# A change to a kernel

A Trainium2 kernel in Tile. Each change is traced through the code before it is run; then its result is given, and at the end why.

## The inputs

From the reference program:

~~~python
D_MODEL = 1024
BATCH = 1
SEQ = 1024
DEPTH = 1
DEC_BATCH = 8
DEC_SEQ = 1
PAST_LEN = 2048
PAGE_SIZE = 128
HEAD_DIM = 64
HEADS_PER_GROUP = 4
ATTN_GROUPS = ((128, 1), (512, 4), (2048, 16))
N_ATTN_GROUPS = len(ATTN_GROUPS)
ATTN_WIDTH = N_ATTN_GROUPS * HEADS_PER_GROUP * HEAD_DIM
ATTN_OUT_WIDTH = HEADS_PER_GROUP * HEAD_DIM
SSM_CH_PER_GROUP = 16
SSM_STATE = 64
SSM_WIDTH = D_MODEL // 2
SSM_GROUPS = SSM_WIDTH // SSM_CH_PER_GROUP
D_FF = 2816
DT_MIN = 0.01
DT_MAX = 0.1
RMS_EPS = 1e-6
Q_BLOCK = 128
COL_Q = SSM_WIDTH
COL_K = COL_Q + ATTN_WIDTH
COL_V = COL_K + ATTN_WIDTH
COL_GATE_SSM = COL_V + ATTN_WIDTH
COL_GATE_ATTN = COL_GATE_SSM + D_MODEL
IN_WIDTH = COL_GATE_ATTN + D_MODEL
kernel_name = "gated_s5_dilated_attn_macaron_step"
~~~

The reference program's inputs, by name, type and shape:

~~~text
x_prompt: float32 [1, 1024, 1024]
x_sample: float32 [8, 1, 1024]
cache_kv_w128: float32 [1, 8, 128, 2, 4, 64]
cache_kv_w512: float32 [1, 8, 512, 2, 4, 64]
cache_kv_w2048: float32 [1, 8, 2048, 2, 4, 64]
state_ssm_re: float32 [1, 8, 32, 64]
state_ssm_im: float32 [1, 8, 32, 64]
g_ffn1: float32 [1, 1024]
w1_gate: float32 [1, 1024, 2816]
w1_up: float32 [1, 1024, 2816]
w1_down: float32 [1, 2816, 1024]
g_mix: float32 [1, 1024]
w_in: float32 [1, 1024, 4864]
g_q: float32 [1, 3, 64]
g_k: float32 [1, 3, 64]
ssm_a_re: float32 [1, 32, 64]
ssm_a_im: float32 [1, 32, 64]
ssm_log_dt: float32 [1, 32]
ssm_b_re: float32 [1, 32, 64, 16]
ssm_b_im: float32 [1, 32, 64, 16]
ssm_c_re: float32 [1, 32, 16, 64]
ssm_c_im: float32 [1, 32, 16, 64]
ssm_d: float32 [1, 512]
w_glu: float32 [1, 512, 512]
b_glu: float32 [1, 512]
w_ssm_proj: float32 [1, 512, 1024]
w_attn_proj: float32 [1, 256, 1024]
w_o: float32 [1, 1024, 1024]
g_ffn2: float32 [1, 1024]
w2_gate: float32 [1, 1024, 2816]
w2_up: float32 [1, 1024, 2816]
w2_down: float32 [1, 2816, 1024]
~~~

## The kernel

This version passes the check below. Parts that the changes do not touch are left out, as marked.

~~~python
import math
from contextlib import ExitStack
import numpy as np
import concourse.bass as bass
import concourse.tile as tile
from concourse import mybir
F32 = mybir.dt.float32
F32R = mybir.dt.float32r
I32 = mybir.dt.int32
AF = mybir.ActivationFunctionType
ALU = mybir.AluOpType
PSUM = bass.MemoryType.PSUM
D = 1024
KT = 8
NT = 1032
CH = 344
NCH = 3
DFF = 2816
NF = DFF // 128
EPS = 1e-6
NEG = -1e30
MAGIC = 12582912.0
WIN = (128, 512, 2048)
DIL = (1, 4, 16)
SB = 4
INS = ['x_prompt', 'x_sample', 'cache_kv_w128', 'cache_kv_w512', 'cache_kv_w2048', 'state_ssm_re', 'state_ssm_im',
       'g_ffn1', 'w1_gate', 'w1_up', 'w1_down', 'g_mix', 'w_in', 'g_q', 'g_k', 'ssm_a_re', 'ssm_a_im', 'ssm_log_dt',
       'ssm_b_re', 'ssm_b_im', 'ssm_c_re', 'ssm_c_im', 'ssm_d', 'w_glu', 'b_glu', 'w_ssm_proj', 'w_attn_proj', 'w_o',
       'g_ffn2', 'w2_gate', 'w2_up', 'w2_down']
OUTS = [(1, 1024, 1024), (8, 1, 1024), (1, 1, 128, 2, 4, 64), (1, 1, 512, 2, 4, 64), (1, 1, 1024, 2, 4, 64),
        (1, 1, 32, 64), (1, 1, 32, 64), (1, 8, 128, 2, 4, 64), (1, 8, 512, 2, 4, 64), (1, 8, 2048, 2, 4, 64),
        (1, 8, 32, 64), (1, 8, 32, 64)]
def st(a, d, n):
    return slice(a, a + d * (n - 1) + 1, d)
class Step:
    def __init__(s, tc, ins, outs):
        s.tc, s.nc, s.i, s.o = tc, tc.nc, ins, outs
        s.n = 0
    def consts(s):
        nc = s.nc
        ip = s.cst.tile([128, 128], I32, name="ip")
        nc.gpsimd.iota(ip, pattern=[[1, 128]], base=0, channel_multiplier=-1)
        s.ident = s.cst.tile([128, 128], F32, name="ident")
        nc.vector.tensor_scalar(s.ident, ip, 0.0, None, op0=ALU.is_equal)
        s.ones = s.cst.tile([128, 128], F32, name="ones")
        nc.vector.memset(s.ones, 1.0)
        s.bones = s.cst.tile([128, 128], F32, name="bones")
        nc.vector.memset(s.bones, 0.0)
        for h in range(2):
            nc.vector.memset(s.bones[64 * h:64 * h + 64, 64 * h:64 * h + 64], 1.0)
        s.eps = s.cst.tile([128, 1], F32, name="eps")
        nc.vector.memset(s.eps, EPS)
        s.gains = s.cst.tile([128, 3, KT], F32, name="gains")
        for z, nm in enumerate(('g_ffn1', 'g_mix', 'g_ffn2')):
            nc.scalar.dma_start(s.gains[:, z], s.i[nm].rearrange("o (k p) -> p (o k)", p=128))
        nc.vector.tensor_scalar(s.gains, s.gains, -0.5, None, op0=ALU.mult)
        s.gqk = s.cst.tile([128, 2, 3], F32, name="gqk")
        for z, nm in enumerate(('g_q', 'g_k')):
            for h in range(2):
                nc.scalar.dma_start(s.gqk[64 * h:64 * h + 64, z], s.i[nm].rearrange("o g d -> d (o g)"))
        nc.vector.tensor_scalar(s.gqk, s.gqk, -0.5, None, op0=ALU.mult)
        s.bglu = s.cst.tile([128, 4], F32, name="bglu")
        nc.scalar.dma_start(s.bglu, s.i['b_glu'].rearrange("o (m p) -> p (o m)", p=128))
        nc.vector.tensor_scalar(s.bglu, s.bglu, 0.5, None, op0=ALU.mult)
    def tables(s, name):
        s.tc.keep_in_program_order(s.nc.scalar.preload_act_table_set(name))
    def rsq(s, pool, p, scale, n=CH):
        nc = s.nc
        v = pool.tile([128, CH], F32, name="rv", bufs=2)
        nc.vector.tensor_scalar(v[:, :n], p, scale, EPS, op0=ALU.mult, op1=ALU.add)
        r0 = pool.tile([128, CH], F32, name="r0", bufs=2)
        nc.scalar.activation(r0[:, :n], p, AF.Ln, scale=scale, bias=s.eps)
        nc.scalar.activation(r0[:, :n], r0[:, :n], AF.Exp, scale=-0.5)
        nc.vector.tensor_mul(v[:, :n], v[:, :n], r0[:, :n])
        nc.vector.tensor_mul(v[:, :n], v[:, :n], r0[:, :n])
        nc.vector.scalar_tensor_tensor(v[:, :n], v[:, :n], 3.0, r0[:, :n], op0=ALU.subtract, op1=ALU.mult)
        return v
    def norm(s, pool, c, z, xT, ah, al):
        nc = s.nc
        s.tables("natural_log_exp_and_others")
        ss = pool.tile([128, CH], F32, name="ss", bufs=1)
        for k in range(KT):
            if k == 0:
                nc.scalar.activation(ss, xT[c][:, k], AF.Square)
            else:
                sq = pool.tile([128, CH], F32, name="sq", bufs=2)
                nc.scalar.activation(sq, xT[c][:, k], AF.Square)
                nc.vector.tensor_add(ss, ss, sq)
        p = s.pt.tile([128, 512], F32, name="pT")
        nc.tensor.matmul(p[:, :CH], s.ones, ss, start=True, stop=True)
        r = s.rsq(pool, p[:, :CH], 1.0 / D)
        for k in range(KT):
            xn = pool.tile([128, CH], F32, name="xn", bufs=2)
            nc.vector.scalar_tensor_tensor(xn, xT[c][:, k], s.gains[:, z, k:k + 1], r, op0=ALU.mult, op1=ALU.mult)
            nc.scalar.copy(ah[c][:, k], xn)
            nc.vector.tensor_sub(al[c][:, k], xn, ah[c][:, k])
    def loadw(s, src, k=KT):
        nc = s.nc
        raw = s.wp.tile([128, KT, 128], F32, name="raw", bufs=2)
        nc.sync.dma_start(raw[:, :k], src)
        s.shift()
        h = s.wp.tile([128, KT, 128], F32R, name="wh", bufs=4)
        l = s.wp.tile([128, KT, 128], F32R, name="wl", bufs=4)
        nc.scalar.copy(h[:, :k], raw[:, :k])
        nc.vector.tensor_sub(l[:, :k], raw[:, :k], h[:, :k])
        return h, l
    def colw(s, w, c0, k=KT):
        return s.loadw(w[0].rearrange("(k p) f -> p k f", p=128)[:, :, c0:c0 + 128], k)
    def mm3(s, p, W, A, kts, first=True, last=True):
        nc = s.nc
        h, l = W
        n = 3 * len(kts)
        i = 0
        for kw, ka in kts:
            for w, a in ((h, A[0]), (h, A[1]), (l, A[0])):
                nc.tensor.matmul(p, w[:, kw], a[:, ka], start=first and i == 0, stop=last and i == n - 1)
                i += 1
    def dense(s, W, c, kts=None, A=None):
        p = s.pm.tile([128, 512], F32, name="pm")
        s.mm3(p[:, :CH], W, A or (s.ah[c], s.al[c]), kts or [(k, k) for k in range(KT)])
        return p[:, :CH]
    def new_act(s):
        s.ah = [s.act.tile([128, KT, CH], F32R, name=f"ah{c}") for c in range(NCH)]
        s.al = [s.act.tile([128, KT, CH], F32R, name=f"al{c}") for c in range(NCH)]
    def ffn(s, hp, tmp, wg, wu, wd, xT, after, fill=None):
        nc = s.nc
        H = {}
        def gateup(f):
            Wg, Wu = s.colw(wg, 128 * f), s.colw(wu, 128 * f)
            hh = hp.tile([128, NCH, CH], F32R, name="hh")
            hl = hp.tile([128, NCH, CH], F32R, name="hl")
            for c in range(NCH):
                pg, pu = s.dense(Wg, c), s.dense(Wu, c)
                h = tmp.tile([128, CH], F32, name="h")
                nc.scalar.activation(h, pg, AF.Silu)
                nc.vector.tensor_mul(h, h, pu)
                nc.scalar.copy(hh[:, c], h)
                nc.vector.tensor_sub(hl[:, c], h, hh[:, c])
            H[f] = hh, hl
        def down(fs):
            W = [s.loadw(wd[0][128 * f:128 * f + 128, :].rearrange("p (m q) -> p m q", q=128)) for f in fs]
            last = fs[-1] == NF - 1
            if last:
                order = [(m, c) for c in range(NCH) for m in range(KT)]
            else:
                order = [(m, c) for m in range(KT) for c in range(NCH)]
            for m, c in order:
                p = s.pm.tile([128, 512], F32, name="pm")[:, :CH]
                for i, f in enumerate(fs):
                    s.mm3(p, W[i], H[f], [(m, c)], i == 0, i == len(fs) - 1)
                nc.vector.scalar_tensor_tensor(xT[c][:, m], p, 0.5, xT[c][:, m], op0=ALU.mult, op1=ALU.add)
                if last and m == KT - 1:
                    after(c)
        for f in range(0, NF, 2):
            gateup(f)
            gateup(f + 1)
            if f and f < NF - 2:
                down((f - 2, f - 1))
            if fill:
                fill(f // 2)
        down(range(NF - 4, NF))
    def pexp(s, out, x, t):
        V = s.nc.vector
        k, r, p, ki = t([128, 32]), t([128, 32]), t([128, 32]), t([128, 32], I32)
        V.tensor_scalar(x, x, -87.0, 88.0, op0=ALU.max, op1=ALU.min)
        V.tensor_scalar(k, x, 1 / math.log(2), MAGIC, op0=ALU.mult, op1=ALU.add)
        V.tensor_scalar(k, k, MAGIC, None, op0=ALU.subtract)
# ... lines 168 to 172 left out
        V.tensor_scalar(ki, k, 127.0, 8388608.0, op0=ALU.add, op1=ALU.mult)
        V.scalar_tensor_tensor(out, p, 1.0, ki.bitcast(F32), op0=ALU.add, op1=ALU.mult)
    def ssm_pools(s, pp, tp):
        def t(sh, dt=F32, pool=None):
            s.n += 1
            return (pool or tp).tile(sh, dt, name=f"st{s.n}")
        return t, lambda sh: t(sh, F32, pp)
    def poles(s, pool):
        s.PO = pool.tile([128, 41, 32], F32, name="PO", bufs=1)
        s.PW = s.PO[:, 0:18].rearrange("p (z k) g -> p z k g", z=2)
        s.ER, s.EI = s.PO[:, 18:28], s.PO[:, 28:38]
        s.rho, s.fr, s.fi = s.PO[:, 38], s.PO[:, 39], s.PO[:, 40]
    def ssm_poles(s, tp):
        nc, i = s.nc, s.i
        V = nc.vector
        t, _ = s.ssm_pools(tp, tp)
# ... lines 189 to 193 left out
        pa = s.pt.tile([128, 512], F32, name="pT")
# ... lines 195 to 207 left out
        V.tensor_scalar(k, k, MAGIC, None, op0=ALU.subtract)
        c1, c2 = 6.28125, float(np.float32(1.9350051879882812e-3))
# ... lines 210 to 214 left out
        nc.scalar.activation(cs, th, AF.Sin, scale=0.5)
        V.tensor_mul(cs, cs, cs)
        V.tensor_scalar(cs, cs, -2.0, 1.0, op0=ALU.mult, op1=ALU.add)
        PW = s.PW
# ... lines 219 to 223 left out
        def cmul(outr, outi, ar, ai, br, bi, n):
            V.tensor_mul(m1[:, :n], ar, br)
            V.tensor_mul(m2[:, :n], ai, bi)
            V.tensor_sub(outr, m1[:, :n], m2[:, :n])
            V.tensor_mul(m1[:, :n], ar, bi)
            V.tensor_mul(m2[:, :n], ai, br)
            V.tensor_add(outi, m1[:, :n], m2[:, :n])
# ... lines 231 to 234 left out
        ER, EI = s.ER, s.EI
# ... lines 236 to 269 left out
    def ssm_tables(s, tp, n):
        nc = s.nc
        P = nc.gpsimd
        if n == 0:
            s.ssm_poles(tp)
            return
        if n > 8:
            return
        for g0 in (4 * n - 4, 4 * n - 2):
            sl = slice(g0, g0 + 2)
            R = tp.tile([128, 2, 2, 128], F32, name="R", bufs=1)
            q1, q2 = tp.tile([128, 2, 64], F32, name="q1", bufs=1), tp.tile([128, 2, 64], F32, name="q2", bufs=1)
            CR, CI = R[:, :, 0], R[:, :, 1]
            P.tensor_copy(CR[:, :, 0], s.ER[:, 3, sl])
            P.tensor_copy(CI[:, :, 0], s.EI[:, 3, sl])
            L = 1
            while L < 128:
                sh = [128, 2, L]
                q = 3 + L.bit_length() - 1
                br, bi = s.ER[:, q, sl, None].to_broadcast(sh), s.EI[:, q, sl, None].to_broadcast(sh)
                P.tensor_mul(q1[:, :, :L], CR[:, :, :L], br)
                P.tensor_mul(q2[:, :, :L], CI[:, :, :L], bi)
                P.tensor_sub(CR[:, :, L:2 * L], q1[:, :, :L], q2[:, :, :L])
                P.tensor_mul(q1[:, :, :L], CR[:, :, :L], bi)
                P.tensor_mul(q2[:, :, :L], CI[:, :, :L], br)
                P.tensor_add(CI[:, :, L:2 * L], q1[:, :, :L], q2[:, :, :L])
                L *= 2
            nc.gpsimd.dma_start(s.r_d[:, sl], R)
    def ssm_setup(s, pp, tp):
        nc, i = s.nc, s.i
        V = nc.vector
# ... lines 301 to 326 left out
        for z, dst in ((0, s.C1), (1, s.C2)):
            pc = s.pt.tile([128, 512], F32, name="pT")
# ... lines 329 to 345 left out
        for z, dst in ((0, s.H), (1, HT)):
            pc = s.pt.tile([128, 512], F32, name="pT")
# ... lines 348 to 360 left out
    def ssm_batch(s, sp, bt):
        nc = s.nc
        V, P = nc.vector, nc.gpsimd
        g0 = 4 * bt
        sl = slice(g0, g0 + 4)
        def T(nm, sh, bufs=2):
            return sp.tile(sh, F32, name=nm, bufs=bufs)
        R = T("R", [128, 4, 2, 128])
        nc.sync.dma_start(R, s.r_d[:, sl])
        CR, CI = R[:, :, 0], R[:, :, 1]
        RH = T("RH", [128, 4, 128])
        P.tensor_copy(RH, s.rho[:, sl, None].to_broadcast([128, 4, 128]))
        P.memset(RH[:, :, 0:1], 0.0)
        def pw(z, n):
            return s.PW[:, z, 0:n, sl].rearrange("p k g -> p g k")[:, :, :, None].to_broadcast([128, 4, n, 16])
        def ch(x, n):
            return x[:, sl, None, :].to_broadcast([128, 4, n, 16])
        def mul(o, a, b):
            for g in range(4):
                V.tensor_mul(o[:, g], a[:, g], b[:, g])
        def flat(x, n):
            return x[:, :, :n].rearrange("p g k c -> p g (k c)")
        BP, CP = T("BP", [128, 4, 8, 16], 1), T("CP", [128, 4, 9, 16])
# ... lines 384 to 391 left out
        pb = s.pt.tile([128, 4, 128], F32, name="pT")
        for g in range(4):
            nc.tensor.transpose(pb[:, g], BP[:, g].rearrange("p k c -> p (k c)"), s.ident)
        BPT = T("BPT", [128, 4, 128])
        nc.scalar.copy(BPT, pb)
        p0 = s.pt.tile([16, 4, 128], F32, name="pT")
# ... lines 398 to 402 left out
        TT = T("TT", [128, 4, 128])
# ... lines 404 to 406 left out
        U = T("U", [128, 4, 144])
# ... lines 408 to 413 left out
        for h in range(2):
            hs = slice(2 * h, 2 * h + 2)
            gs = slice(g0 + 2 * h, g0 + 2 * h + 2)
            pv = s.pt.tile([128, 2, 144], F32, name="pT")
# ... lines 418 to 428 left out
        ZT = T("VT", [128, 4, 128], 1)
        nc.scalar.mul(ZT[0:64], z[64:128], -1.0)
        nc.scalar.copy(ZT[64:128], z[0:64])
        S = T("S", [128, 4, 137])
# ... lines 433 to 438 left out
        Y = T("Y", [128, 4, 136])
        for h in range(2):
            py = s.pt.tile([128, 2, 136], F32, name="pT")
# ... lines 442 to 448 left out
    def ssm_finish(s, sp):
        nc = s.nc
        p = s.pt.tile([128, 512], F32, name="pT")
        nc.tensor.transpose(p[:32, :128], s.fin, s.ident)
        f = sp.tile([32, 128], F32, name="finT", bufs=1)
        nc.vector.tensor_copy(f, p[:32, :128])
        nc.sync.dma_start(s.o[5][0, 0], f[:, 0:64])
        nc.sync.dma_start(s.o[6][0, 0], f[:, 64:128])
        p = s.pt.tile([128, 512], F32, name="pT")
        for q in range(2):
            nc.tensor.transpose(p[:, 128 * q:128 * q + 128], s.ns.rearrange("p b g -> p (b g)")[:, 128 * q:128 * q + 128], s.ident)
        f2 = sp.tile([128, 2, 128], F32, name="nsT", bufs=1)
        nc.vector.tensor_copy(f2, p[:, :256].rearrange("p (a b) -> p a b", a=2))
        for k in range(2):
            nc.sync.dma_start(s.o[10 + k][0].rearrange("b g p -> (b g) p").rearrange("(q r) p -> r q p", q=2),
                              f2[:, :, 64 * k:64 * k + 64])
    def att_setup(s, tp):
        nc = s.nc
        V = nc.vector
        ip, ev = tp.tile([128, 256], I32, name="aip"), tp.tile([128, 128], I32, name="aev")
        f = tp.tile([128, 256], F32, name="aif")
        s.m12, s.m3 = s.cst.tile([128, 256], F32, name="m12"), s.cst.tile([128, 128], F32, name="m3")
        nc.gpsimd.iota(ip, pattern=[[-1, 256]], base=128, channel_multiplier=1)
        V.tensor_copy(f, ip)
        V.tensor_scalar(s.m12, f, 0.0, NEG, op0=ALU.is_lt, op1=ALU.mult)
        V.tensor_scalar(f, f, 128.0, NEG, op0=ALU.is_gt, op1=ALU.mult)
# ... lines 475 to 477 left out
        V.tensor_scalar(s.m3, s.m3, NEG, None, op0=ALU.mult)
        V.tensor_add(s.m3, s.m3, s.m12[:, 128:256])
    def block(s, g, b):
        if g == 0:
            return slice(128 * b, 128 * b + 128)
        if g == 1:
            return st(b // 2 + 512 * (b % 2), 4, 128)
        return st(b, 8, 128)
    def keys(s, g, b):
        two = (b > 0) if g == 0 else (b % 2 == 1) if g == 1 else False
        if not two:
            return s.block(g, b), [b], s.m3 if g == 2 else s.m12[:, 128:]
        return (slice(128 * b - 128, 128 * b + 128) if g == 0 else st(b // 2, 4, 256)), [b - 1, b], s.m12
    def make_v(s, ap, hp, g, vT):
        nc = s.nc
        vx = ap.tile([128, 8, 192], F32, name="vx")
        nc.gpsimd.memset(vx[:, :, 64:128], 1.0)
        for hb in range(2):
            p = s.pt.tile([128, 4, 128], F32, name="pT")
            for b in range(4):
                nc.tensor.transpose(p[:, b], vT[:, s.block(g, 4 * hb + b)], s.ident)
            nc.scalar.copy(vx[:, 4 * hb:4 * hb + 4].rearrange("p b (x d) -> p b x d", d=64)[:, :, 0:3:2],
                           p.rearrange("p b (x d) -> p b x d", d=64))
        o = s.o[2 + g][0, 0]
        for b in range(8):
            src = vx[:, b].rearrange("p (x d) -> p x d", d=64)[:, 0:3:2]
            if g == 0:
                if b == 7:
                    nc.sync.dma_start(o[:, 1, 2 * hp:2 * hp + 2, :], src)
            elif g == 1:
                if b % 2:
                    nc.sync.dma_start(o[st(b // 2, 4, 128), 1, 2 * hp:2 * hp + 2, :], src)
            else:
                nc.sync.dma_start(o[st(b, 8, 128), 1, 2 * hp:2 * hp + 2, :], src)
        return vx
    def store_k(s, ap, hp, g, kT):
        nc = s.nc
        n = min(WIN[g], 1024) // 128
        o = s.o[2 + g][0, 0].rearrange("(b p) x h d -> p b x (h d)", p=128)
        for b0 in range(0, n, 4):
            nb = min(4, n - b0)
            p = s.pt.tile([128, 4, 128], F32, name="pT")
            for b in range(nb):
                t0 = 1024 - 128 * n + 128 * (b0 + b)
                nc.tensor.transpose(p[:, b], kT[:, t0:t0 + 128], s.ident)
            ko = ap.tile([128, 4, 128], F32, name="w", bufs=2)
            nc.vector.tensor_copy(ko[:, :nb], p[:, :nb])
            nc.sync.dma_start(o[:, b0:b0 + nb, 0, 128 * hp:128 * hp + 128], ko[:, :nb])
    def store_sample(s, ap, hp, g, qT, kT, vT):
        nc = s.nc
        sk = ap.tile([128, 3, 8], F32, name="sk")
        for z, x in enumerate((qT, kT, vT)):
            nc.vector.tensor_copy(sk[:, z], x[:, 1024:1032])
        p = s.pt.tile([128, 512], F32, name="pT")
        nc.tensor.transpose(p[:24, :128], sk.rearrange("p z b -> p (z b)"), s.ident)
        so = ap.tile([24, 128], F32, name="so")
        nc.vector.tensor_copy(so, p[:24, :128])
        c0 = 256 * g + 128 * hp
        nc.sync.dma_start(s.s_d.rearrange("z b f -> (z b) f")[:, c0:c0 + 128], so)
        for z in range(2):
            nc.sync.dma_start(s.o[7 + g][0, :, WIN[g] - 1, z, 2 * hp:2 * hp + 2, :],
                              so[8 * z + 8:8 * z + 16].rearrange("p (h d) -> p h d", d=64))
    def unit(s, ap, hp, g, qT, kT, vx):
        nc = s.nc
        V = nc.vector
        out = []
        for h in range(2):
            mx, nm = ap.tile([128, 8], F32, name="mx"), ap.tile([128, 8], F32, name="nm")
            num = ap.tile([128, 8, 128], F32, name="num", bufs=6)
            hs = slice(64 * h, 64 * h + 64)
            acc = None
            for b in range(8):
                ks, kb, mask = s.keys(g, b)
                nk = 128 * len(kb)
                p = s.pt.tile([128, 256], F32, name="pT")
                nc.tensor.matmul(p[:, :nk], qT[hs, s.block(g, b)], kT[hs, ks], start=True, stop=True)
                sm = ap.tile([128, 256], F32, name="sm", bufs=3)
                V.tensor_tensor_reduce(sm[:, :nk], p[:, :nk], mask, 0.125, -3.0e38, ALU.add, ALU.max, mx[:, b:b + 1])
                V.tensor_scalar(nm[:, b:b + 1], mx[:, b:b + 1], -1.0, None, op0=ALU.mult)
                nc.scalar.activation(sm[:, :nk], sm[:, :nk], AF.Exp, bias=nm[:, b:b + 1])
                pt = s.pt.tile([128, 2, 128], F32, name="pT")
                for i in range(len(kb)):
                    nc.tensor.transpose(pt[:, i], sm[:, 128 * i:128 * i + 128], s.ident)
                P = ap.tile([128, 2, 128], F32, name="P", bufs=3)
                (V.tensor_copy if b % 2 else nc.scalar.copy)(P[:, :len(kb)], pt[:, :len(kb)])
                if b % 4 == 0:
                    acc = s.pacc.tile([128, 4, 128], F32, name="acc")
                for i, k in enumerate(kb):
                    nc.tensor.matmul(acc[:, b % 4], vx[:, k, 64 * h:64 * h + 128], P[:, i], start=i == 0, stop=i == len(kb) - 1)
                if b % 4 == 3:
                    nc.scalar.copy(num[:, b - 3:b + 1], acc)
            pm = s.pt.tile([128, 512], F32, name="pT")
            nc.tensor.transpose(pm[:8, :128], mx, s.ident)
            mt = ap.tile([8, 128], F32, name="mt")
            V.tensor_copy(mt, pm[:8, :128])
            nc.sync.dma_start(s.m_d[hp * 2 + h, g], mt)
            out.append(num)
        return out
    def combine(s, ap, hp, nums):
        nc = s.nc
        V = nc.vector
        def view(t, g, hf):
            if g == 0:
                return t[:, 4 * hf:4 * hf + 4].rearrange("p b n -> p (b n)")
            if g == 1:
                return t.rearrange("p (r f) n -> p n r f", f=2)[:, :, :, hf]
            return t.rearrange("p j n -> p n j")[:, 64 * hf:64 * hf + 64]
        def nat(t, g):
            if g == 0:
                return t
            return t.rearrange("p (n r) -> p n r", r=4 * g)
        for h in range(2):
            for hf in range(2):
                mv = []
                for g in range(3):
                    m = ap.tile([128, 512], F32, name=f"mb{g}", bufs=1)
                    src = s.m_d[hp * 2 + h, g]
                    if g == 0:
                        sv = src[4 * hf:4 * hf + 4, :]
                    elif g == 1:
                        sv = src.rearrange("(r f) n -> f r n", f=2)[hf]
                    else:
                        sv = src[:, 64 * hf:64 * hf + 64]
                    a = sv.shape[0]
                    nc.sync.dma_start(m.rearrange("p (a n) -> p a n", a=a), sv[None].to_broadcast([128] + list(sv.shape)))
                    mv.append(m if g == 0 else m.rearrange("p (r n) -> p n r", r=a))
                mt = ap.tile([128, 512], F32, name="mtop", bufs=1)
                V.tensor_max(nat(mt, 1), nat(mv[0], 1), mv[1])
                V.tensor_max(nat(mt, 2), nat(mt, 2), mv[2])
                acc = ap.tile([128, 512], F32, name="cacc", bufs=1)
                for g in range(3):
                    w = ap.tile([128, 512], F32, name="w", bufs=2)
                    V.tensor_sub(nat(w, g), mv[g], nat(mt, g))
                    nc.scalar.activation(w, w, AF.Exp)
                    if g == 0:
                        V.tensor_mul(acc, w, view(nums[g][h], g, hf))
                    else:
                        V.tensor_mul(nat(w, g), nat(w, g), view(nums[g][h], g, hf))
                        V.tensor_add(acc, acc, w)
                r = ap.tile([128, 512], F32, name="mtop", bufs=1)
                a, b = (slice(0, 64), slice(64, 128)) if h == 0 else (slice(64, 128), slice(0, 64))
                V.reciprocal(r[a], acc[b])
                V.tensor_mul(s.ao[a, hp, 512 * hf:512 * hf + 512], r[a], acc[a])
    def sample_att(s, ap, hp):
        nc = s.nc
        V = nc.vector
        f0 = 128 * hp
        sc = ap.tile([128, 3, 16], F32, name="ssc", bufs=1)
        vs = []
        def big():
            return ap.tile([128, 8, 128], F32, name="num", bufs=6)
        for g in range(3):
# ... lines 630 to 633 left out
            V.tensor_mul(qb, qb, kt)
            V.tensor_reduce(sc[:, g], qb.rearrange("p b (h d) -> p (b h) d", d=64), op=ALU.add, axis=mybir.AxisListType.X)
        eq, ek = big(), big()
        for z, t in ((0, eq), (1, ek)):
            nc.sync.dma_start(t[:3], s.s_d[z].rearrange("b (g f) -> g b f", g=3)[:, :, f0:f0 + 128])
        V.tensor_mul(eq[:3], eq[:3], ek[:3])
        se = ap.tile([3, 16], F32, name="sse", bufs=1)
        V.tensor_reduce(se, eq[:3].rearrange("p b (h d) -> p (b h) d", d=64), op=ALU.add, axis=mybir.AxisListType.X)
        for g in range(3):
            vt = big()
            cv = s.i['cache_kv_w%d' % WIN[g]][0].rearrange("b (r e) x h d -> e r b x (h d)", e=DIL[g])[0]
            nc.sync.dma_start(vt, cv[:, :, 1, f0:f0 + 128])
            vs.append(vt)
        ev = big()
        nc.sync.dma_start(ev[:3], s.s_d[2].rearrange("b (g f) -> g b f", g=3)[:, :, f0:f0 + 128])
        ps = s.pt.tile([128, 512], F32, name="pT")
        for g in range(3):
            nc.tensor.transpose(ps[:16, 128 * g:128 * g + 128], sc[:, g], s.ident)
        nc.tensor.transpose(ps[:16, 384:387], se, s.ident[:3, :3])
        mx, dn = ap.tile([16, 1], F32, name="smx", bufs=1), ap.tile([16, 1], F32, name="sdn", bufs=1)
        V.tensor_reduce(mx, ps[:16, :387], op=ALU.max, axis=mybir.AxisListType.X)
        V.tensor_scalar(mx, mx, -0.125, None, op0=ALU.mult)
        P = ap.tile([16, 387], F32, name="sP", bufs=1)
        nc.scalar.activation(P, ps[:16, :387], AF.Exp, scale=0.125, bias=mx)
        V.tensor_reduce(dn, P, op=ALU.add, axis=mybir.AxisListType.X)
        V.reciprocal(dn, dn)
        V.tensor_scalar(P, P, dn, None, op0=ALU.mult)
        pt = s.pt.tile([128, 4, 16], F32, name="pT")
        for g in range(3):
            nc.tensor.transpose(pt[:, g], P[:, 128 * g:128 * g + 128], s.ident[:16, :16])
        nc.tensor.transpose(pt[:3, 3], P[:, 384:387], s.ident[:16, :16])
        PT = ap.tile([128, 4, 16], F32, name="sPT", bufs=1)
        V.tensor_copy(PT[:, 0:3], pt[:, 0:3])
        V.tensor_copy(PT[:3, 3], pt[:3, 3])
        po = s.pt.tile([128, 8, 2], F32, name="pT")
        for b in range(8):
            for g in range(3):
                nc.tensor.matmul(po[:, b], vs[g][:, b], PT[:, g, 2 * b:2 * b + 2], start=g == 0, stop=False)
            nc.tensor.matmul(po[:, b], ev[:3, b], PT[:3, 3, 2 * b:2 * b + 2], start=False, stop=True)
        for h in range(2):
            nc.vector.tensor_copy(s.ao[64 * h:64 * h + 64, hp, 1024:1032], po[64 * h:64 * h + 64, :, h])
    def run(s):
        tc, nc, i = s.tc, s.nc, s.i
        with ExitStack() as ctx:
            def pool(c, name, bufs=1, **kw):
                return c.enter_context(tc.tile_pool(name=name, bufs=bufs, reuse_waits="tile", **kw))
# ... lines 680 to 683 left out
            s.g_d = tc.dram_tile([16, 128, NCH, CH], F32, name="g_d")
            s.m_d = tc.dram_tile([4, 3, 8, 128], F32, name="m_d")
            s.p_d = tc.dram_tile([128, 41, 32], F32, name="p_d")
            s.r_d = tc.dram_tile([128, 32, 2, 128], F32, name="r_d")
            s.s_d = tc.dram_tile([3, 8, 768], F32, name="s_d")
            s.x_d = tc.dram_tile([NCH, 128, KT, CH], F32, name="x_d")
            s.cst = pool(ctx, "cst")
            s.wp = pool(ctx, "wp")
            s.act = pool(ctx, "act")
            def psum(c, a, b, n=0, acc=0):
                s.pm, s.pt = pool(c, "pm", a, space=PSUM), pool(c, "pt", b, space=PSUM)
                if n:
                    s.pn = pool(c, "pn", n, space=PSUM)
                    s.pacc = pool(c, "pacc", acc, space=PSUM)
            s.consts()
            copies = []
            for g in (2, 1, 0):
                for b in range(8):
                    n = WIN[g] - 1
                    for r0 in range(0, n, 256):
                        r1 = min(n, r0 + 256)
                        copies.append((s.o[7 + g][0, b, r0:r1].rearrange("r x h d -> r (x h d)"),
                                       i['cache_kv_w%d' % WIN[g]][0, b, r0 + 1:r1 + 1].rearrange("r x h d -> r (x h d)")))
            def shift():
                if copies:
                    tc.keep_in_program_order(nc.scalar.dma_start(*copies.pop(0)))
            s.shift = shift
            with ExitStack() as c1:
                psum(c1, 6, 2)
                xp, tmp = pool(c1, "xp"), pool(c1, "tmp", 2)
                xT = [xp.tile([128, KT, CH], F32, name=f"xT{c}") for c in range(NCH)]
                with ExitStack() as c_:
# ... lines 716 to 719 left out
                for c in range(NCH):
                    s.norm(tmp, c, 0, xT, s.ah, s.al)
                def after(c):
                    if c == 0:
                        s.new_act()
                    s.norm(tmp, c, 1, xT, s.ah, s.al)
                    nc.sync.dma_start(s.x_d[c], xT[c])
                s.ffn(hp, tmp, i['w1_gate'], i['w1_up'], i['w1_down'], xT, after, lambda n: s.ssm_tables(stp, n))
            with ExitStack() as c2:
                psum(c2, 3, 3, 1, 1)
                s.mix(c2)
            with ExitStack() as c4:
                psum(c4, 6, 2)
                xp = pool(c4, "xp2")
                xT = [xp.tile([128, KT, CH], F32, name=f"xT{c}") for c in range(NCH)]
                for c in range(NCH):
                    nc.sync.dma_start(xT[c], s.x_d[c])
                tmp = pool(c4, "tmp2", 2)
                mh, ml = s.ah, s.al
                s.new_act()
                for c in range(NCH):
                    for m in range(KT):
                        W = s.colw(i['w_o'], 128 * m)
                        p = s.dense(W, c, A=(mh[c], ml[c]))
                        nc.vector.scalar_tensor_tensor(xT[c][:, m], p, 0.5, xT[c][:, m], op0=ALU.mult, op1=ALU.add)
                    s.norm(tmp, c, 2, xT, s.ah, s.al)
                hpc = ExitStack()
                hp = pool(hpc, "hp2", 4)
                s.ffn(hp, tmp, i['w2_gate'], i['w2_up'], i['w2_down'], xT, lambda c: s.store_x(tmp, xT, c))
                while copies:
                    shift()
                hpc.close()
    def load_x(s, tmp, xT):
        nc = s.nc
        for b in range(9):
            n = 128 if b < 8 else 8
            xr = tmp.tile([128, D], F32, name="xr", bufs=2)
            nc.sync.dma_start(xr[:n], s.i['x_prompt'][0, 128 * b:128 * b + 128, :] if b < 8 else s.i['x_sample'][:, 0, :])
            for hf in range(2):
                p = s.pt.tile([128, 4, 128], F32, name="pT")
                for k in range(4):
                    nc.tensor.transpose(p[:, k, :n], xr[:n, (hf * 4 + k) * 128:(hf * 4 + k + 1) * 128], s.ident[:n, :n])
                c0 = 128 * b
                while c0 < 128 * b + n:
                    c = c0 // CH
                    c1 = min((c + 1) * CH, 128 * b + n)
                    (nc.vector.tensor_copy if hf else nc.scalar.copy)(
                        xT[c][:, 4 * hf:4 * hf + 4, c0 - c * CH:c1 - c * CH], p[:, :, c0 - 128 * b:c1 - 128 * b])
                    c0 = c1
    def store_x(s, tmp, xT, c):
        nc = s.nc
        y = s.o[0][0]
        if True:
            for t0 in range(0, CH, 128):
                n = min(128, CH - t0)
                xr = tmp.tile([128, D], F32, name="xr", bufs=1)
                for hf in range(2):
                    p = s.pt.tile([128, 4, 128], F32, name="pT")
                    for k in range(4):
                        nc.tensor.transpose(p[:n, k], xT[c][:, 4 * hf + k, t0:t0 + n], s.ident)
                    (nc.vector.tensor_copy if hf else nc.scalar.copy)(
                        xr[:n, 512 * hf:512 * hf + 512].rearrange("p (k q) -> p k q", q=128), p[:n])
                g0 = c * CH + t0
# ... lines 783 to 786 left out
    def gate(s, gp, m):
        nc = s.nc
        W = s.colw(s.i['w_in'], 2816 + 128 * m)
        for c in range(NCH):
            p = s.dense(W, c)
            g = gp.tile([128, CH], F32, name="gt", bufs=2)
            nc.scalar.activation(g, p, AF.Tanh, scale=0.5)
            nc.sync.dma_start(s.g_d[m][:, c], g)
    def qk_tile(s, ap, tmp, z, hp, g):
        nc = s.nc
        W = s.colw(s.i['w_in'], 512 + 768 * z + 256 * g + 128 * hp)
        t = ap.tile([128, NT], F32, name="qT" if z == 0 else "kT")
        for c in range(NCH):
            p = s.dense(W, c)
            tc_ = t[:, CH * c:CH * c + CH]
            nc.scalar.copy(tc_, p)
            sq = tmp.tile([128, CH], F32, name="hsq", bufs=1)
            nc.scalar.activation(sq, tc_, AF.Square)
            p2 = s.pn.tile([128, 512], F32, name="pn")
            nc.tensor.matmul(p2[:, :CH], s.bones, sq, start=True, stop=True)
            r = s.rsq(tmp, p2[:, :CH], 1.0 / 64)
            nc.vector.scalar_tensor_tensor(tc_, tc_, s.gqk[:, z, g:g + 1], r, op0=ALU.mult, op1=ALU.mult)
        return t
    def v_tile(s, ap, hp, g):
        W = s.colw(s.i['w_in'], 512 + 1536 + 256 * g + 128 * hp)
        t = ap.tile([128, NT], F32, name="vT", bufs=1)
        for c in range(NCH):
            s.nc.scalar.copy(t[:, CH * c:CH * c + CH], s.dense(W, c))
        return t
    def mix(s, ctx):
        tc, nc, i = s.tc, s.nc, s.i
        def pool(c, name, bufs=1, **kw):
            return c.enter_context(tc.tile_pool(name=name, bufs=bufs, reuse_waits="tile", **kw))
        with ExitStack() as c2:
            aop = pool(c2, "aop")
            s.ao = aop.tile([128, 2, NT], F32, name="ao")
            with ExitStack() as c_:
                s.att_setup(pool(c_, "atmp"))
            gp = pool(c2, "gp")
            with ExitStack() as c:
                up, kp = pool(c, "up", 2), pool(c, "kp")
                for m in range(4):
                    W = s.colw(i['w_in'], 128 * m)
                    ut, us = up.tile([128, 8, 128], F32, name="ut"), up.tile([128, 8], F32, name="us")
                    for ch in range(NCH):
                        p = s.dense(W, ch)
                        nn = 43 if ch < 2 else 42
                        nc.scalar.copy(ut[:, :, 43 * ch:43 * ch + nn].rearrange("p j n -> p n j"),
                                       p[:, :8 * nn].rearrange("p (n j) -> p n j", j=8))
                        if ch == 2:
                            nc.scalar.copy(us, p[:, 336:344])
                    for g in range(8):
                        dst = s.u_d[8 * m + g, 7, 0]
                        nc.sync.dma_start(bass.AP(tensor=dst.tensor, offset=dst.offset, ap=[[128, 16], [-2048, 8], [1, 128]]),
                                          ut[16 * g:16 * g + 16])
                    nc.sync.dma_start(s.us_d[128 * m:128 * m + 128], us)
                with ExitStack() as c_:
                    s.ssm_setup(kp, pool(c_, "ktmp"))
                s.tables("gelu_apprx_tanh_and_others")
                sp = pool(c, "sp", 2)
                for bt in range(8):
                    s.ssm_batch(sp, bt)
                    s.gate(gp, bt)
                s.ssm_finish(sp)
            s.tables("natural_log_exp_and_others")
            with ExitStack() as c:
                qp, ap, tmp = pool(c, "qp", 2), pool(c, "ap", 2), pool(c, "tmpq", 2)
                for hp in range(2):
                    nums = []
                    for g in range(3):
                        qT, kT, vT = s.qk_tile(qp, tmp, 0, hp, g), s.qk_tile(qp, tmp, 1, hp, g), s.v_tile(qp, hp, g)
                        vx = s.make_v(qp, hp, g, vT)
                        s.store_sample(ap, hp, g, qT, kT, vT)
                        s.store_k(ap, hp, g, kT)
                        nums.append(s.unit(ap, hp, g, qT, kT, vx))
                    s.combine(ap, hp, nums)
                for hp in range(2):
# ... lines 864 to 866 left out
            with ExitStack() as c:
                yp = pool(c, "yp")
                yn = yp.tile([128, 4, NT], F32, name="yn")
                s.new_act()
                tp = pool(c, "tp3", 2)
                for m in range(4):
                    yt = tp.tile([128, 8, 128], F32, name="yt", bufs=1)
# ... lines 874 to 877 left out
                    for ch in range(NCH):
                        y = yn[:, m, CH * ch:CH * ch + CH]
                        nc.scalar.copy(s.ah[ch][:, m], y)
                        nc.vector.tensor_sub(s.al[ch][:, m], y, s.ah[ch][:, m])
                gh, gl = yp.tile([128, 4, NT], F32R, name="gh"), yp.tile([128, 4, NT], F32R, name="gl")
                for m in range(4):
                    W = s.colw(i['w_glu'], 128 * m, 4)
                    for ch in range(NCH):
                        cs = slice(CH * ch, CH * ch + CH)
                        p = s.dense(W, ch, [(k, k) for k in range(4)])
                        t = tp.tile([128, CH], F32, name="sg")
                        nc.scalar.activation(t, p, AF.Tanh, bias=s.bglu[:, m:m + 1], scale=0.5)
                        nc.vector.scalar_tensor_tensor(t, t, 1.0, yn[:, m, cs], op0=ALU.add, op1=ALU.mult)
                        nc.scalar.mul(gh[:, m, cs], t, 0.5)
                        nc.vector.scalar_tensor_tensor(gl[:, m, cs], t, 0.5, gh[:, m, cs].bitcast(F32), op0=ALU.mult, op1=ALU.subtract)
                oh, ol = yp.tile([128, 2, NT], F32R, name="oh"), yp.tile([128, 2, NT], F32R, name="ol")
                for hp in range(2):
                    nc.scalar.copy(oh[:, hp], s.ao[:, hp])
                    nc.vector.tensor_sub(ol[:, hp], s.ao[:, hp], oh[:, hp])
                s.new_act()
                for m in range(KT):
                    gs, ga = tp.tile([128, NCH, CH], F32, name="gs", bufs=1), tp.tile([128, NCH, CH], F32, name="ga", bufs=1)
# ... lines 900 to 902 left out
                    for ch in range(NCH):
                        cs = slice(CH * ch, CH * ch + CH)
                        pa = s.dense(Ws, ch, [(k, k) for k in range(4)], (gh[:, :, cs], gl[:, :, cs]))
                        pb = s.dense(Wa, ch, [(k, k) for k in range(2)], (oh[:, :, cs], ol[:, :, cs]))
                        t = tp.tile([128, CH], F32, name="t1")
                        t2 = tp.tile([128, CH], F32, name="t2")
                        nc.vector.scalar_tensor_tensor(t, gs[:, ch], 1.0, pa, op0=ALU.add, op1=ALU.mult)
                        nc.vector.scalar_tensor_tensor(t2, ga[:, ch], 1.0, pb, op0=ALU.add, op1=ALU.mult)
                        nc.vector.tensor_add(t, t, t2)
                        nc.scalar.copy(s.ah[ch][:, m], t)
                        nc.vector.tensor_sub(s.al[ch][:, m], t, s.ah[ch][:, m])
def step_kernel(tc, *aps):
    ins = dict(zip(INS, aps[:len(INS)]))
    Step(tc, ins, aps[len(INS):]).run()
def kernel(**inputs):
    import concourse.bacc as _bacc
# ... lines 919 to 921 left out
    for name in INS:
        a = np.ascontiguousarray(inputs[name])
        arrays[f"in_{name}_dram"] = a
        args.append(nc.dram_tensor(f"in_{name}_dram", a.shape, mybir.dt.from_np(a.dtype), kind="ExternalInput").ap())
    for i, shape in enumerate(OUTS):
        args.append(nc.dram_tensor(f"out_{i}_dram", shape, F32, kind="ExternalOutput").ap())
    with tile.TileContext(nc) as tc:
        step_kernel(tc, *args)
    r = _run(nc, [arrays], core_ids=[0])
    return tuple(r.results[0][f"out_{i}_dram"] for i in range(len(OUTS)))
~~~

## The check

Each version is built for the chip and then run in the instruction-level simulator with its race detector on. The run must end, and the outputs must be finite and agree with the reference within bounds. A version can fail by a data race, a semaphore race, a deadlock, NaN or inf, wrong values, a read of memory that it has not written, or a refusal by the build. The simulator fills memory that was never written with NaN and refuses most reads of bytes that still belong to an earlier tile. Tile gives a tile its slot at its first write; tiles of one tag take their slots in the order in which the code first writes them, while other ready work may be reordered; a deadlock over slots is found when the kernel is built. The race detector takes semaphore waits and drains, with what follows from them, as order. Queue order serves between TensorE's matmuls and transposes, except in the row-tile case below; on another engine it does not order a compute instruction's write after an earlier compute instruction's read, whatever the distance. It also counts as data races, when nothing orders them, two engines on one PSUM bank and 32-partition quadrant, reads included; two matmuls from different row tiles of one tiling mode into one bank and quadrant; and two Pool instructions in which different Q7 cores both read or both write the same 16 partitions, the cores being counted from each operand's start partition. A wait on an engine's compute instruction covers its earlier compute instructions. Most reads of SBUF or PSUM bytes last written under another tensor's name are refused, padding included.

## Change 1, to the kernel above

~~~diff
--- before.py
+++ after.py
@@ -20,6 +20,8 @@
 EPS = 1e-6
 NEG = -1e30
 MAGIC = 12582912.0
+LN2 = math.log(2.0)
+RC = (0.9999999722595986, -0.5000001942512718, 0.3752462980896746, -0.31223542387747644)
 WIN = (128, 512, 2048)
 DIL = (1, 4, 16)
 SB = 4
@@ -50,34 +52,33 @@
             nc.vector.memset(s.bones[64 * h:64 * h + 64, 64 * h:64 * h + 64], 1.0)
         s.eps = s.cst.tile([128, 1], F32, name="eps")
         nc.vector.memset(s.eps, EPS)
+        s.seed = s.cst.tile([128, 1], F32, name="seed")
+        nc.vector.memset(s.seed, 0.5 * LN2 * (127.0 - 0.043035666))
         s.gains = s.cst.tile([128, 3, KT], F32, name="gains")
         for z, nm in enumerate(('g_ffn1', 'g_mix', 'g_ffn2')):
             nc.scalar.dma_start(s.gains[:, z], s.i[nm].rearrange("o (k p) -> p (o k)", p=128))
-        nc.vector.tensor_scalar(s.gains, s.gains, -0.5, None, op0=ALU.mult)
         s.gqk = s.cst.tile([128, 2, 3], F32, name="gqk")
         for z, nm in enumerate(('g_q', 'g_k')):
             for h in range(2):
                 nc.scalar.dma_start(s.gqk[64 * h:64 * h + 64, z], s.i[nm].rearrange("o g d -> d (o g)"))
-        nc.vector.tensor_scalar(s.gqk, s.gqk, -0.5, None, op0=ALU.mult)
         s.bglu = s.cst.tile([128, 4], F32, name="bglu")
         nc.scalar.dma_start(s.bglu, s.i['b_glu'].rearrange("o (m p) -> p (o m)", p=128))
         nc.vector.tensor_scalar(s.bglu, s.bglu, 0.5, None, op0=ALU.mult)
-    def tables(s, name):
-        s.tc.keep_in_program_order(s.nc.scalar.preload_act_table_set(name))
     def rsq(s, pool, p, scale, n=CH):
         nc = s.nc
-        v = pool.tile([128, CH], F32, name="rv", bufs=2)
-        nc.vector.tensor_scalar(v[:, :n], p, scale, EPS, op0=ALU.mult, op1=ALU.add)
-        r0 = pool.tile([128, CH], F32, name="r0", bufs=2)
-        nc.scalar.activation(r0[:, :n], p, AF.Ln, scale=scale, bias=s.eps)
-        nc.scalar.activation(r0[:, :n], r0[:, :n], AF.Exp, scale=-0.5)
-        nc.vector.tensor_mul(v[:, :n], v[:, :n], r0[:, :n])
-        nc.vector.tensor_mul(v[:, :n], v[:, :n], r0[:, :n])
-        nc.vector.scalar_tensor_tensor(v[:, :n], v[:, :n], 3.0, r0[:, :n], op0=ALU.subtract, op1=ALU.mult)
-        return v
+        v, r0, t, e = (pool.tile([128, CH], F32, name=f"rs{z}", bufs=1 + (z == 3))[:, :n] for z in range(4))
+        nc.scalar.activation(v, p, AF.Identity, scale=scale, bias=s.eps)
+        nc.scalar.activation(r0, v.bitcast(I32), AF.Exp, scale=-0.5 * LN2 / 8388608.0, bias=s.seed)
+        nc.scalar.activation(t, r0, AF.Square)
+        nc.vector.tensor_mul(v, v, t)
+        nc.vector.tensor_scalar(e, v, 1.0, None, op0=ALU.subtract)
+        nc.vector.tensor_scalar(t, e, RC[3], RC[2], op0=ALU.mult, op1=ALU.add)
+        nc.vector.tensor_mul(t, t, e)
+        nc.vector.scalar_tensor_tensor(t, t, RC[1], e, op0=ALU.add, op1=ALU.mult)
+        nc.vector.scalar_tensor_tensor(e, t, RC[0], r0, op0=ALU.add, op1=ALU.mult)
+        return e
     def norm(s, pool, c, z, xT, ah, al):
         nc = s.nc
-        s.tables("natural_log_exp_and_others")
         ss = pool.tile([128, CH], F32, name="ss", bufs=1)
         for k in range(KT):
             if k == 0:
@@ -540,39 +541,41 @@
     def unit(s, ap, hp, g, qT, kT, vx):
         nc = s.nc
         V = nc.vector
-        out = []
+        mx, nm = ap.tile([128, 2, 8], F32, name="mx"), ap.tile([128, 2, 8], F32, name="nm")
+        num = [ap.tile([128, 8, 128], F32, name="num", bufs=6) for _ in range(2)]
+        for b in range(8):
+            ks, kb, mask = s.keys(g, b)
+            nb = len(kb)
+            nk = 128 * nb
+            p = s.ps.tile([128, 2, 256], F32, name="ps")
+            sm = ap.tile([128, 2, 256], F32, name="sm", bufs=2)
+            for h in range(2):
+                hs = slice(64 * h, 64 * h + 64)
+                nc.tensor.matmul(p[:, h, :nk], qT[hs, s.block(g, b)], kT[hs, ks], start=True, stop=True)
+            for h in range(2):
+                V.tensor_tensor_reduce(sm[:, h, :nk], p[:, h, :nk], mask, 0.125, -3.0e38, ALU.add, ALU.max, mx[:, h, b:b + 1])
+            V.tensor_scalar(nm[:, :, b], mx[:, :, b], -1.0, None, op0=ALU.mult)
+            for h in range(2):
+                nc.scalar.activation(sm[:, h, :nk], sm[:, h, :nk], AF.Exp, bias=nm[:, h, b:b + 1])
+            pt = s.pt.tile([128, 2, 2, 128], F32, name="pT")
+            for h in range(2):
+                for i in range(nb):
+                    nc.tensor.transpose(pt[:, h, i], sm[:, h, 128 * i:128 * i + 128], s.ident)
+            P = ap.tile([128, 2, 2, 128], F32, name="P", bufs=2)
+            (V.tensor_copy if b % 2 else nc.scalar.copy)(P[:, :, :nb], pt[:, :, :nb])
+            acc = s.pacc.tile([128, 2, 128], F32, name="acc")
+            for h in range(2):
+                for i, k in enumerate(kb):
+                    nc.tensor.matmul(acc[:, h], vx[:, k, 64 * h:64 * h + 128], P[:, h, i], start=i == 0, stop=i == nb - 1)
+            for h in range(2):
+                (nc.scalar.copy if h else V.tensor_copy)(num[h][:, b], acc[:, h])
+        pm = s.pt.tile([128, 512], F32, name="pT")
+        nc.tensor.transpose(pm[:16, :128], mx.rearrange("p h b -> p (h b)"), s.ident)
+        mt = ap.tile([16, 128], F32, name="mt")
+        V.tensor_copy(mt, pm[:16, :128])
         for h in range(2):
-            mx, nm = ap.tile([128, 8], F32, name="mx"), ap.tile([128, 8], F32, name="nm")
-            num = ap.tile([128, 8, 128], F32, name="num", bufs=6)
-            hs = slice(64 * h, 64 * h + 64)
-            acc = None
-            for b in range(8):
-                ks, kb, mask = s.keys(g, b)
-                nk = 128 * len(kb)
-                p = s.pt.tile([128, 256], F32, name="pT")
-                nc.tensor.matmul(p[:, :nk], qT[hs, s.block(g, b)], kT[hs, ks], start=True, stop=True)
-                sm = ap.tile([128, 256], F32, name="sm", bufs=3)
-                V.tensor_tensor_reduce(sm[:, :nk], p[:, :nk], mask, 0.125, -3.0e38, ALU.add, ALU.max, mx[:, b:b + 1])
-                V.tensor_scalar(nm[:, b:b + 1], mx[:, b:b + 1], -1.0, None, op0=ALU.mult)
-                nc.scalar.activation(sm[:, :nk], sm[:, :nk], AF.Exp, bias=nm[:, b:b + 1])
-                pt = s.pt.tile([128, 2, 128], F32, name="pT")
-                for i in range(len(kb)):
-                    nc.tensor.transpose(pt[:, i], sm[:, 128 * i:128 * i + 128], s.ident)
-                P = ap.tile([128, 2, 128], F32, name="P", bufs=3)
-                (V.tensor_copy if b % 2 else nc.scalar.copy)(P[:, :len(kb)], pt[:, :len(kb)])
-                if b % 4 == 0:
-                    acc = s.pacc.tile([128, 4, 128], F32, name="acc")
-                for i, k in enumerate(kb):
-                    nc.tensor.matmul(acc[:, b % 4], vx[:, k, 64 * h:64 * h + 128], P[:, i], start=i == 0, stop=i == len(kb) - 1)
-                if b % 4 == 3:
-                    nc.scalar.copy(num[:, b - 3:b + 1], acc)
-            pm = s.pt.tile([128, 512], F32, name="pT")
-            nc.tensor.transpose(pm[:8, :128], mx, s.ident)
-            mt = ap.tile([8, 128], F32, name="mt")
-            V.tensor_copy(mt, pm[:8, :128])
-            nc.sync.dma_start(s.m_d[hp * 2 + h, g], mt)
-            out.append(num)
-        return out
+            nc.sync.dma_start(s.m_d[hp * 2 + h, g], mt[8 * h:8 * h + 8])
+        return num
     def combine(s, ap, hp, nums):
         nc = s.nc
         V = nc.vector
@@ -690,11 +693,12 @@
             s.cst = pool(ctx, "cst")
             s.wp = pool(ctx, "wp")
             s.act = pool(ctx, "act")
-            def psum(c, a, b, n=0, acc=0):
+            def psum(c, a, b, n=0, acc=0, sc=0):
                 s.pm, s.pt = pool(c, "pm", a, space=PSUM), pool(c, "pt", b, space=PSUM)
                 if n:
                     s.pn = pool(c, "pn", n, space=PSUM)
                     s.pacc = pool(c, "pacc", acc, space=PSUM)
+                    s.ps = pool(c, "ps", sc, space=PSUM)
             s.consts()
             copies = []
             for g in (2, 1, 0):
@@ -726,7 +730,7 @@
                     nc.sync.dma_start(s.x_d[c], xT[c])
                 s.ffn(hp, tmp, i['w1_gate'], i['w1_up'], i['w1_down'], xT, after, lambda n: s.ssm_tables(stp, n))
             with ExitStack() as c2:
-                psum(c2, 3, 3, 1, 1)
+                psum(c2, 3, 1, 1, 1, 2)
                 s.mix(c2)
             with ExitStack() as c4:
                 psum(c4, 6, 2)
@@ -842,13 +846,11 @@
                     nc.sync.dma_start(s.us_d[128 * m:128 * m + 128], us)
                 with ExitStack() as c_:
                     s.ssm_setup(kp, pool(c_, "ktmp"))
-                s.tables("gelu_apprx_tanh_and_others")
                 sp = pool(c, "sp", 2)
                 for bt in range(8):
                     s.ssm_batch(sp, bt)
                     s.gate(gp, bt)
                 s.ssm_finish(sp)
-            s.tables("natural_log_exp_and_others")
             with ExitStack() as c:
                 qp, ap, tmp = pool(c, "qp", 2), pool(c, "ap", 2), pool(c, "tmpq", 2)
                 for hp in range(2):
~~~

### Trace

1. The diff, in order.
 - Constants: `LN2` and `RC` are added.
 - `consts`: a new `s.seed` [128,1] in pool `cst`. The two `-0.5` scalings of `s.gains` and `s.gqk` go.
 - `tables` is removed, with its printed calls in `norm` and `mix`.
 - `rsq`: tags `rv`, `r0` (2 slots each) become `rs0`, `rs1`, `rs2` (1 each) and `rs3` (2). The chain of operations is new.
 - `unit`: heads are merged. Scores go to one tile `ps` [128,2,256], and `sm`, `P`, `pT`, `acc` each hold both heads; `mx`/`nm` are [128,2,8], `mt` is [16,128].
 - `psum`: a new pool `ps`. The mix phase takes 3,1,1,1,2 banks.

2. Sign and scale of `rsq`. Formerly the result was (v·r0²−3)·r0, about −2/sqrt(v), and the gains carried −0.5. Now `t` = RC3·e+RC2, then ·e, then (t+RC1)·e, then (t+RC0)·r0. That is r0·(1 − e/2 + 0.375e² − 0.312e³), the series of (1+e)^(-1/2) with e = v·r0² − 1. The result is +1/sqrt(v), so unscaled gains are right in both `norm` and `qk_tile`.

3. The seed. log2(v) is about bits/2^23 − 127 + 0.043. Then exp(−0.5·LN2·log2 v) has scale `-0.5 * LN2 / 8388608.0` and bias 0.5·LN2·(127−0.043), which are the lines' values. The mantissa approximation is off by at most about 0.043 in log2, so r0 is within 1.5 percent and |e| within about 3 percent. The next series term is near 0.27·e⁴, about 2e-7. The Exp argument subtracts numbers near 44, giving an error of a few 1e-6, which the polynomial corrects since e is computed from the actual r0. v is at least 1e-6, so nothing overflows.

4. Legality and first writers in `rsq`. `AF.Identity` reads PSUM with a [128,1] bias `s.eps`, written by a memset. `s.seed` has its memset in `consts` before any `norm`. `v.bitcast(I32)` reads the same tile's own bytes. All `n` = CH = 344 columns of `v` are written. VectorE and ScalarE handle all operands in SBUF apart from `p`.

5. Slots of `rsq`. v, r0 and t have one slot each. Call 2's `v` needs call 1's `v` finished, whose last read is the `e` subtraction, and this does not depend on call 2. `e` is returned as `r` and has two slots; its readers are the eight products in `norm`, or one in `qk_tile`. No cycle.

6. Removed table preloads. They carry no data. The back end puts a load before every activation needing one, as the Trainium skill states under "ScalarE: Activation LUTs", so only time is at stake. A call to `tables` in the omitted lines of `run` cannot be seen.

7. Bank count in mix: 3+1+1+1+2 = 8. `ps` is 2·256·4 = 2048 bytes, exactly one bank. `pT` [128,2,2,128] is also 2048. `acc` [128,2,128] is 1024, one bank. It fits.

8. Does one `pT` slot deadlock? `make_v`: transposes, then one copy, then the next. `store_k` and `store_sample` are the same. In `sample_att`, local `ps` is last read by the Exp, before `pt` is first written; `pt` is copied to `PT` before `po`. `ssm_finish`: `f` is copied before the second `p`. `unit`: `pt` is copied to `P` before the next b. In the printed lines no two are live at once. Parts of `ssm_batch` and `ssm_setup` are omitted, so they stay unjudged.

9. `unit`, b = 0, g = 0. `keys` gives one block, nk = 128. The code writes
 `p = s.ps.tile([128, 2, 256], F32, name="ps")` and then, for h in 0, 1,
 `nc.tensor.matmul(p[:, h, :nk], qT[hs, s.block(g, b)], kT[hs, ks], start=True, stop=True)`.
 h = 0: `hs` = 0:64, stationary and moving operands on partitions 0-63, K = 64. Output is all 128 partitions, bytes 0-511 of the bank.
 h = 1: `hs` = 64:128, operands start at partition 64, K = 64. Output is the same 128 partitions, bytes 1024-1535 of the same bank.

10. Are these different row tiles? The row position follows the partition where the operands start, so the first sits at row 0 and the second at row 64. Both span 64 rows and 128 output columns: one tiling mode, two row tiles. Both land in one bank and in all four quadrants. Their columns are disjoint, but separation by address inside a bank does not help: "PSUM — Partial Sum Buffer" in the Trainium skill says two TensorE writes from different row tiles into one bank and quadrant collide and software must synchronise them.

11. Does anything stand between them? Matmul h = 1 follows h = 0 directly. The `tensor_tensor_reduce` pair comes in the next loop, after both. Neither matmul reads what the other writes. Both are TensorE instructions, so between them only queue order exists, and the check does not let queue order serve across row tiles. In the removed code each head had its own `p` in a bank of its own, and a reuse of that bank came after a VectorE read of the old tile; the merge took that separation away.

12. Middle trip, g = 0, b = 4: nk = 256, so h = 0 fills bytes 0-1023 and h = 1 fills 1024-2047, again the same bank. Last trip, g = 2, b = 7: nk = 128, the same pair. All 24 trips per hp repeat it. `ps` having 2 slots separates successive b, not the two heads.

13. The rest of `unit`. Transposes into `pt` have K = 128 and so share one row position. `acc[:, 0]` closes its group before `acc[:, 1]` starts, so clearing the bank's bits loses nothing. VectorE reads `acc[:, 0]` and ScalarE reads `acc[:, 1]` from one bank, but Tile serialises different engines on one bank within a tensor. `P[:, :, :nb]` and `pt[:, :, :nb]` are fully written for the part read. `mx` transposed gives rows 8h+b; `mt[8 * h:8 * h + 8]` goes to head h. Right.

14. `num` has 6 slots. Each `unit` takes two, first written at b = 0 in the order 0, 1. Three groups fill six, and `combine` frees them before hp = 1. SBUF growth: `sm` +1 KiB, `P` +1 KiB, `rsq` +1376 bytes. Small; the total cannot be formed.

15. Weighing. The arithmetic of `rsq`, the bank count and the printed slot orders hold. The score matmuls of the two heads, at rows 0 and 64, write one bank and quadrant with no semaphore between them. This follows from program text on every schedule, at the first `unit` call, and values may well stay right otherwise. The forecast is a data race reported as a PSUM conflict between the two row tiles.

Verdict before the run: it fails with a data race (chance of passing: 5 in 100).

### Result

The version was refused by the build.

~~~text
ValueError: Not enough space for pool "tmpq" with 8.0625 kb per partition, max_allocated=0 in MemoryType.SB. There was 6.1875 kb per partition left
  Pool allocated at kernel.py:823
  line 931, in kernel: step_kernel(tc, *args)
  line 918, in step_kernel: Step(tc, ins, aps[len(INS):]).run()
  line 680, in run: with ExitStack() as ctx:
~~~

## Trying a fix

Pool "tmpq" asks 8.0625 kb per partition and finds 6.1875 kb. Its tags are `hsq`, `rs0`, `rs1`, `rs2` at one slot and `rs3` at two: 6 × 1376 = 8256 bytes, formerly 6880. 6336 bytes are left. The merged `sm` and `P` went from 3 × 1024 to 2 × 2048 bytes each, `mx` and `nm` added 128 together, and `s.seed` 32 padded, taking 2208. The old version thus had 8544 left. A repair must return 1920 bytes. One `P` slot returns 2048 and keeps the merged heads and the new `rsq`; dropping one `rs3` slot returns only 1376. The build stopped before the race of steps 9 to 11 could be tested, so each head's scores also get their own one-bank `ps` tile.

~~~diff
--- before.py
+++ after.py
@@ -548,11 +548,11 @@
             nb = len(kb)
             nk = 128 * nb
-            p = s.ps.tile([128, 2, 256], F32, name="ps")
+            p = [s.ps.tile([128, 256], F32, name="ps") for _ in range(2)]
             sm = ap.tile([128, 2, 256], F32, name="sm", bufs=2)
             for h in range(2):
                 hs = slice(64 * h, 64 * h + 64)
-                nc.tensor.matmul(p[:, h, :nk], qT[hs, s.block(g, b)], kT[hs, ks], start=True, stop=True)
+                nc.tensor.matmul(p[h][:, :nk], qT[hs, s.block(g, b)], kT[hs, ks], start=True, stop=True)
             for h in range(2):
-                V.tensor_tensor_reduce(sm[:, h, :nk], p[:, h, :nk], mask, 0.125, -3.0e38, ALU.add, ALU.max, mx[:, h, b:b + 1])
+                V.tensor_tensor_reduce(sm[:, h, :nk], p[h][:, :nk], mask, 0.125, -3.0e38, ALU.add, ALU.max, mx[:, h, b:b + 1])
             V.tensor_scalar(nm[:, :, b], mx[:, :, b], -1.0, None, op0=ALU.mult)
             for h in range(2):
@@ -562,5 +562,5 @@
                 for i in range(nb):
                     nc.tensor.transpose(pt[:, h, i], sm[:, h, 128 * i:128 * i + 128], s.ident)
-            P = ap.tile([128, 2, 2, 128], F32, name="P", bufs=2)
+            P = ap.tile([128, 2, 2, 128], F32, name="P", bufs=1)
             (V.tensor_copy if b % 2 else nc.scalar.copy)(P[:, :, :nb], pt[:, :, :nb])
             acc = s.pacc.tile([128, 2, 128], F32, name="acc")
~~~

With 6336 + 2048 = 8384 bytes left, the 8256 of "tmpq" fit with 128 spare. The next `P` waits for the `acc` matmuls of its predecessor, which need nothing later, so no slot cycle arises. The two `ps` slots hold the two heads in separate banks, and a reuse follows a VectorE read; the bank count stays eight. Remaining risks are the single `pT` slot in left-out `ssm_batch` and `ssm_setup` lines, and the accuracy of the new `rsq`. Chance of passing: 82 in 100.

The patched version passed the check.

The run confirms that the patched version fits, builds and passes the check; it was not run on a chip. The patch cures the shortage. It gives up the second `P` slot and the overlap of one block's copy with the previous block's `acc` matmuls, and `ps` no longer holds two blocks. The separate score tiles were not tested alone, so the race is not proven.

## Why change 1 failed

The rule that decides is that a pool claims, on each partition, the padded bytes of every tag times its slots, and that pools open together share SBUF. It comes from the build's message and the tile shapes. Before the change, `tmpq` needed 6880 bytes of about 8544, and that slack of 1664 bytes let the pool fit.

On a chip. The build refuses this version, so no program exists and nothing reaches a chip.

The trace in hindsight. Step 14 went wrong: "Small; the total cannot be formed." It counted +1 KiB, +1 KiB and +1376 bytes, left out `mx`/`nm`, and assumed room.

The printed tiles nearly give the total, in bytes: `wp` 40960, `act` 66048, `aop` 8256, `gp` 2752, `qp` 32928, `ap` 51744, printed `cst` tiles 3808, together 206496. The Trainium skill's page "SBUF — State Buffer" gives about 208 KiB usable, 212992 bytes. That leaves at most about 6496, too little for `tmpq`.

Step 15 therefore ranked first a fault that needs a built program. Steps 9 to 12, on score matmuls at rows 0 and 64 sharing one `ps` bank, rest on the PSUM page and the check's row-tile rule, but no run tested that race. The patched version does not have it: each head's scores get their own `ps` tile.

To carry over. When a change adds slots or tags or widens tiles, add up every live pool in bytes, tag by tag and slot by slot, before ranking any runtime fault first.
